# A change to a kernel

A Trainium2 kernel in Tile. Each change is traced through the code before it is run; then its result is given, and at the end why.

## The inputs

From the reference program:

~~~python
D_MODEL = 1024
BATCH = 1
SEQ = 1024
DEPTH = 2
GRID_W = 64
CTX_LEN = 256
BR_W = 512
D_A = BR_W
N_A = 64
H_A = D_A // N_A
R_DECAY = 64
R_ICLR = 64
GN_EPS = 64e-5
D_B = BR_W
CONV_K = 3
H_C = 4
DH_C = 64
DV_C = 2 * DH_C
D_QC = H_C * 2 * DH_C
D_C = H_C * DV_C
Q_BLOCK = 128
ROPE_BASE = 10000.0
N_BRANCH = 3
RMS_EPS = 1e-6
IN_WIDTHS = (D_A, D_A, D_A, R_DECAY, R_DECAY, R_ICLR, R_ICLR, D_A,
             D_B, D_B, D_B, D_B,
             D_QC, D_QC, D_C, D_C,
             N_BRANCH * D_MODEL)
N_IN = 4 * D_A + 2 * R_DECAY + 2 * R_ICLR + 4 * D_B + 2 * D_QC + 2 * D_C + N_BRANCH * D_MODEL
kernel_name = "hybrid_rwkv7_shortconv_diffattn_prefix_dit"
_drawn_inputs = setup_inputs
def setup_inputs(seed: int = 0) -> dict:
    key = jax.random.key(seed)
    ks = jax.random.split(key, 26)
    L, D = DEPTH, D_MODEL
    def nrm(k, shape, scale):
        return jax.random.normal(k, shape, jnp.float32) * scale
    return {
        "x": nrm(ks[0], (BATCH, SEQ, D), 1.0),
        "c": nrm(ks[1], (BATCH, D), 1.0),
        "ctx": nrm(ks[2], (BATCH, CTX_LEN, D), 1.0),
        "c_ctx": nrm(ks[3], (D,), 1.0),
        "w_mod": nrm(ks[4], (L, D, 3 * D), 0.5 * D ** -0.5),
        "b_mod": nrm(ks[5], (L, 3 * D), 0.02),
        "norm_g": 1.0 + nrm(ks[6], (L, D), 0.02),
        "w_in": nrm(ks[7], (L, D, N_IN), D ** -0.5),
        "decay_w0": jax.random.uniform(ks[8], (L, 2, D_A), jnp.float32, -5.0, 1.0),
        "decay_up": nrm(ks[9], (L, 2, R_DECAY, D_A), 0.1 * R_DECAY ** -0.5),
        "iclr_a0": nrm(ks[10], (L, 2, D_A), 0.5),
        "iclr_up": nrm(ks[11], (L, 2, R_ICLR, D_A), 0.1 * R_ICLR ** -0.5),
        "k_k": 0.85 + nrm(ks[12], (L, D_A), 0.05),
        "k_a": 1.0 + nrm(ks[13], (L, D_A), 0.05),
        "r_k": nrm(ks[14], (L, H_A, N_A), 0.1),
        "gn_g": 1.0 + nrm(ks[15], (L, D_A), 0.02),
        "gn_b": nrm(ks[16], (L, D_A), 0.02),
        "conv_w": nrm(ks[17], (L, CONV_K, D_B), CONV_K ** -0.5),
        "conv_b": nrm(ks[18], (L, D_B), 0.02),
        "qk_norm_g": 1.0 + nrm(ks[19], (L, 2, DH_C), 0.02),
        "lambda_qk": nrm(ks[20], (L, 4, DH_C), 0.1),
        "subln_g": 1.0 + nrm(ks[21], (L, DV_C), 0.02),
        "w_branch": nrm(ks[22], (L, N_BRANCH, BR_W, D), BR_W ** -0.5),
        "w_out": nrm(ks[23], (L, D, D), D ** -0.5),
    }
def setup_inputs(seed=0):
    import zlib
    import numpy as np
    out = dict(_drawn_inputs(seed))
    spreads = {}
    factors = {'norm_g': 4.55,
     'decay_up': 52.409,
     'iclr_up': 7.914,
     'k_k': 59.08,
     'k_a': 37.131,
     'gn_g': 64.0,
     'gn_b': 64.0,
     'conv_b': 43.564,
     'qk_norm_g': 26.201,
     'lambda_qk': 8.0,
     'subln_g': 64.0,
     'iclr_a0': 3.448}
    for name, (base, spread) in spreads.items():
        noise = np.random.default_rng([zlib.crc32(name.encode()), seed]).standard_normal(out[name].shape)
        drawn = base * np.exp(spread * noise) if base else spread * noise
        out[name] = __import__('jax').numpy.asarray(drawn.astype(out[name].dtype))
    for name, factor in factors.items():
        out[name] = (out[name] * factor).astype(out[name].dtype)
    return out
~~~

## The kernel

This version passes the check below. Parts that the changes do not touch are left out, as marked.

~~~python
import math
from contextlib import ExitStack
import concourse.bass as bass
import concourse.tile as tile
from concourse import mybir
from concourse._compat import with_exitstack
F32 = mybir.dt.float32
F32R = mybir.dt.float32r
I32 = mybir.dt.int32
AF = mybir.ActivationFunctionType
ALU = mybir.AluOpType
AX = mybir.AxisListType
PSUM = bass.MemoryType.PSUM
DRAM = bass.MemoryType.DRAM
NL = 2
T = 1280
TL = 1024
GROUPS = {True: [(0, 512), (512, 512), (1024, 256)], False: [(0, 512), (512, 512)]}
KAPPA = math.exp(-0.5)
FTH = 1
B_LW, B_KR, B_V, B_QD, B_KD, B_VD, B_UC, B_GZ, B_ZA, B_ZC, B_G = 0, 1, 5, 7, 9, 11, 13, 17, 21, 23, 25
V_W0, V_A0, V_KK, V_KA, V_RK, V_GG, V_GB, V_CW, V_CB, V_NG, V_BM, V_SG, NV = (
    0, 8, 16, 20, 24, 28, 32, 36, 48, 52, 60, 84, 85)
C_ID, C_BO, C_CM, C_MASK, C_ONE, C_SELB, C_SEL, C_E, C_J, NCONST = (
    0, 128, 256, 384, 512, 544, 672, 674, 930, 1058)
@with_exitstack
def tile_backbone(ctx: ExitStack, tc: tile.TileContext, xT_in, cond_in, w_mod, vecs, w_in, d_up, a_up,
                  qkg, lqk, w_br, w_out, consts, rope, out):
    nc = tc.nc
    te, ve, se, gp, dma = nc.tensor, nc.vector, nc.scalar, nc.gpsimd, nc.sync
    def pool(name, bufs=1, space=None, es=ctx):
        kw = {} if space is None else {"space": space}
        return es.enter_context(tc.tile_pool(name=name, bufs=bufs, **kw))
    const = pool("const")
# ... lines 35 to 40 left out
    def pj_tile():
        pjn[0] += 1
        return pjs[pjn[0] // 2 % len(pjs)].tile([128, 512], F32, tag="pj", name="pjt")
    cst = const.tile([128, NCONST], F32, name="cst")
# ... lines 45 to 51 left out
    jrev = cst[:, C_J:C_J + 128]
    sel2 = cst[:, C_SEL:C_SEL + 2]
    eye4 = cst[:, C_E:C_E + 256].rearrange("p (i m) -> p i m", m=8)
    eps = const.tile([128, 4], F32, name="eps")
    for i, v in enumerate((1e-6, 1e-12, 64e-5, 0.5)):
        ve.memset(eps[:, i:i + 1], v)
    rst = const.tile([128, 8, 64], F32, name="rst")
    ve.memset(rst, 1.0)
    ve.memset(rst[:, :, 0:1], 0.0)
    sc32 = const.tile([128, 8, 32], F32, name="sc32")
    ve.memset(sc32, 0.0)
    def dtile(shape, name):
        return dr.tile(shape, F32, name=name)
# ... lines 65 to 77 left out
    o_dr = [[dtile([128, T], f"o{l}_{h}") for h in range(4)] for l in range(NL)]
    hT = [None]
    def big_pair(nm, groups):
        tiles = {}
        for g, (t0, n) in enumerate(GROUPS[True]):
            if (t0, n) in groups:
                tiles[t0] = [big.tile([128, 8, n], F32R, tag=f"big{x}{g}", name=f"{nm}{x}{g}") for x in "hl"]
        return tiles
    def tok(tiles, k, t0, n):
        base = 0 if t0 < 512 else 512 if t0 < 1024 else 1024
        return tuple(t[:, k, t0 - base:t0 - base + n] for t in tiles[base])
    def split(hi, lo, src):
        se.copy(out=hi, in_=src)
        ve.tensor_tensor(out=lo, in0=src, in1=hi, op=ALU.subtract)
    def wblock(src, nk=8):
        res = []
        for q in range(nk // 4):
            raw = wp.tile([128, 4, 256], F32, tag="wraw", name="wraw", bufs=2)
            dma.dma_start(out=raw, in_=src[:, 4 * q:4 * q + 4, :])
            hi = wp.tile([128, 4, 256], F32R, tag="whi", name="whi", bufs=3)
            lo = wp.tile([128, 4, 256], F32R, tag="wlo", name="wlo", bufs=3)
            split(hi, lo, raw)
            res.append((hi, lo))
        return res
    def mm3(ps, terms):
        n = 3 * len(terms)
        c = 0
        for (sh, sl), (mh, ml) in terms:
            for a, b in ((sh, mh), (sh, ml), (sl, mh)):
                te.matmul(out=ps, lhsT=a, rhs=b, start=(c == 0), stop=(c == n - 1))
                c += 1
    def cm_group(w, j, mov, t0, n):
        ps = pj_tile()
        terms = []
        for k in range(4 * len(w)):
            hi, lo = w[k // 4]
            s = slice(128 * j, 128 * j + 128)
            terms.append(((hi[:, k % 4, s], lo[:, k % 4, s]),
                          tok(mov, k, t0, n) if isinstance(mov, dict) else
                          (mov[0][:, k, t0:t0 + n], mov[1][:, k, t0:t0 + n])))
        mm3(ps[:, :n], terms)
        return ps[:, :n]
    def cm_block(w, j, mov, groups, cb):
        for t0, n in groups:
            cb(cm_group(w, j, mov, t0, n), t0, n)
    def tm_block(w, pairs, cb, late=lambda f: f()):
        for i0 in pairs:
            ps = pj_tile().rearrange("p (e f) -> p e f", e=2)
            for e in range(2):
                t0 = (i0 + e) * 128
                terms = []
                for k in range(8):
                    hi, lo = w[k // 4]
                    terms.append((tok(hT[0], k, t0, 128),
                                  (hi[:, k % 4, :], lo[:, k % 4, :])))
                mm3(ps[:, e, :], terms)
            late(lambda ps=ps, i0=i0: cb(ps, i0))
    def rsqrt_to(o, src, scale, ei, tmp):
        se.activation(out=tmp, in_=src, func=AF.Ln, scale=scale, bias=0.0 if ei is None else eps[:, ei:ei + 1])
        se.activation(out=o, in_=tmp, func=AF.Exp, scale=-0.5)
    def newton(rs, x, scale, tmp):
        ve.tensor_tensor(out=tmp, in0=rs, in1=rs, op=ALU.mult)
        ve.scalar_tensor_tensor(out=tmp, in0=x, scalar=-0.5 * scale, in1=tmp, op0=ALU.mult, op1=ALU.mult)
        ve.scalar_tensor_tensor(out=rs, in0=tmp, scalar=1.5, in1=rs, op0=ALU.add, op1=ALU.mult)
    def rsqrt_small(o, x, tmp):
        ve.tensor_scalar(out=tmp.bitcast(I32), in0=x.bitcast(I32), scalar1=1, scalar2=None, op0=ALU.logical_shift_right)
        ve.tensor_scalar(out=o.bitcast(I32), in0=tmp.bitcast(I32), scalar1=-1.0, scalar2=float(0x5f3759df),
                         op0=ALU.mult, op1=ALU.add)
        for _ in range(3):
            newton(o, x, 1.0, tmp)
    ones_t = const.tile([128, 128], F32, name="ones_t")
    ve.memset(ones_t, 1.0)
    cond = const.tile([128, 8, 2], F32, name="cond")
    cth = const.tile([128, 8, 2], F32, name="cth")
    dma.dma_start(out=cond, in_=cond_in)
    se.activation(out=cth, in_=cond, func=AF.Tanh, scale=0.5)
    ve.tensor_scalar(out=cth, in0=cth, scalar1=0.5, scalar2=0.5, op0=ALU.mult, op1=ALU.add)
    ve.tensor_tensor(out=sc32[:, :, 0:2], in0=cth, in1=cond, op=ALU.mult)
    vec, modT, G, up, hv = [], [], [], [], []
    for l in range(NL):
        vec.append(small.tile([128, NV], F32, name=f"vec{l}"))
        dma.dma_start(out=vec[l], in_=vecs[l])
        modT.append(small.tile([128, 24, 2], F32, name=f"modT{l}"))
        G.append(small.tile([128, 8, 2], F32, name=f"G{l}"))
        hv.append(small.tile([128, NV], F32, name=f"hv{l}"))
        ve.tensor_scalar(out=hv[l], in0=vec[l], scalar1=0.5, scalar2=None, op0=ALU.mult)
    def mod_stage(l, blocks, tags=(("wm", 1),)):
        for x, b in enumerate(blocks):
            ps = pj_tile()
            tag, nb = tags[x % len(tags)]
            raw = wp.tile([128, 8, 128], F32, tag=tag, name="wm", bufs=nb)
            dma.dma_start(out=raw, in_=w_mod[l, b])
            for k in range(8):
                g = k % 4
                te.matmul(out=ps[32 * g:32 * g + 32, 0:128], lhsT=sc32[:, k, :], rhs=raw[:, k, :],
                          start=(k < 4), stop=(k >= 4), skip_group_check=True)
            mr = small.tile([128, 128], F32, tag="mr", name="mr", bufs=2)
            ve.tensor_copy(out=mr, in_=ps[:, 0:128])
            pm = pj_tile()
            te.matmul(out=pm[:, 0:2], lhsT=mr, rhs=sel2, start=True, stop=True)
            m = modT[l][:, b, :]
            ve.tensor_scalar(out=m, in0=pm[:, 0:2], scalar1=vec[l][:, V_BM + b:V_BM + b + 1], scalar2=None, op0=ALU.add)
            if 8 <= b < 16:
                ve.tensor_scalar(out=G[l][:, b - 8, :], in0=m, scalar1=1.0, scalar2=vec[l][:, V_NG + b - 8:V_NG + b - 7],
                                 op0=ALU.add, op1=ALU.mult)
            elif b >= 16:
                ve.tensor_scalar(out=m, in0=m, scalar1=0.5, scalar2=None, op0=ALU.mult)
    def norm_stage(l, xt, groups, sp, pps):
        for t0, n in groups:
            ci = 1 if t0 >= TL else 0
            ps = pps.tile([128, 512], F32, tag="st", name="st")
            for k in range(8):
                sq = sp.tile([128, 512], F32, tag="sq", name="sq", bufs=2)
                se.activation(out=sq[:, :n], in_=xt[k][:, t0:t0 + n], func=AF.Square)
                g = k % 4
                te.matmul(out=ps[32 * g:32 * g + 32, :n], lhsT=one32, rhs=sq[:, :n], start=(k < 4), stop=(k >= 4),
                          skip_group_check=True)
            st = sp.tile([128, 512], F32, tag="sts", name="sts", bufs=1)
            ve.tensor_copy(out=st[:, :n], in_=ps[:, :n])
            ps2 = pps.tile([128, 512], F32, tag="st", name="st")
            te.matmul(out=ps2[:, :n], lhsT=selb, rhs=st[:, :n], start=True, stop=True)
            rs = sp.tile([128, 512], F32, tag="rs", name="rs", bufs=1)
            ve.tensor_scalar(out=st[:, :n], in0=ps2[:, :n], scalar1=1.0 / 1024, scalar2=1e-6, op0=ALU.mult, op1=ALU.add)
            t = sp.tile([128, 512], F32, tag="ht", name="ht", bufs=2)
            rsqrt_to(rs[:, :n], st[:, :n], 1.0, None, t[:, :n])
            newton(rs[:, :n], st[:, :n], 1.0, t[:, :n])
            for k in range(8):
                t = sp.tile([128, 512], F32, tag="ht", name="ht", bufs=2)
                ve.scalar_tensor_tensor(out=t[:, :n], in0=xt[k][:, t0:t0 + n], scalar=G[l][:, k, ci:ci + 1],
                                        in1=rs[:, :n], op0=ALU.mult, op1=ALU.mult)
                sh = modT[l][:, k, ci:ci + 1]
                hi, lo = tok(hT[0], k, t0, n)
                se.activation(out=hi, in_=t[:, :n], func=AF.Identity, bias=sh)
                ve.scalar_tensor_tensor(out=lo, in0=t[:, :n], scalar=sh, in1=hi, op0=ALU.add, op1=ALU.subtract)
    lam = [None]
    dd_all = [None]
    def proj_stage(l, lowp, les):
        full = l < NL - 1
        gall, gq = GROUPS[True], GROUPS[full]
        tall = list(range(0, 10, 2))
        tq = tall if full else list(range(0, 8, 2))
        h_ = hT[0]
        es = ExitStack()
        p1 = pool("p1", es=es)
        ps = pool("p1s", bufs=2, space=PSUM, es=es)
        def t512(tag, bufs=2, n=512, dt=F32):
            return p1.tile([128, n], dt, tag=tag, name=tag, bufs=bufs)
        low = [[lowp.tile([128, T], F32R, tag=f"low{i}{d}", name=f"low{i}{d}") for d in range(2)] for i in range(2)]
        w = wblock(w_in[l, B_LW])
        for t0, n in [gall[y] for y in ((1, 2, 0) if l else (0, 1, 2))]:
            for i in range(2):
                p = cm_group(w, i, h_, t0, n)
                tl = lowp.tile([128, 512], F32, tag="tl", name="tl")
                se.activation(out=tl[:, :n], in_=p, func=AF.Copy if i else AF.Tanh)
                ll = lowp.tile([128, 512], F32R, tag="ll", name="ll")
                for d in range(2):
# ... lines 234 to 238 left out
        oka = p1.tile([128, 4], F32, tag="oka", name="oka")
        ve.tensor_scalar(out=oka, in0=hv[l][:, V_KA:V_KA + 4], scalar1=-1.0, scalar2=1.0, op0=ALU.mult, op1=ALU.add)
        def streams(pr, t0, n, uh, ul, ksb, kk, r):
            nc_ = n // 64
            for d in range(2):
                c0 = (1280 - t0 - n) // 64 if d else (0 if t0 >= TL else 4 + t0 // 64)
                rev = (lambda a: a[:, :n][:, ::-1]) if d else (lambda a: a[:, :n])
                c3 = lambda a: rev(a).rearrange("p (c t) -> p c t", t=64)
                f3 = lambda a: a[:, :n].rearrange("p (c t) -> p c t", t=64)
                tws = []
                for i, o in enumerate((V_W0, V_A0)):
                    pw = ps.tile([128, 512], F32, tag="pw", name="pw")
                    h = slice(64 * d, 64 * d + 64)
                    te.matmul(out=pw[:, :n], lhsT=uh[:, 2 * i + d, :], rhs=low[i][d][:, t0:t0 + n], start=True, stop=False)
                    te.matmul(out=pw[:, :n], lhsT=ul[h, 2 * i + d, :], rhs=low[i][d][h, t0:t0 + n], start=False, stop=True)
                    tw = t512(f"tw{i}", bufs=1)
                    c = o + 4 * d + pr
                    se.activation(out=tw[:, :n], in_=rev(pw), func=AF.Tanh, scale=0.5, bias=hv[l][:, c:c + 1])
                    tws.append(tw)
                tw, ta = tws
                se.activation(out=tw[:, :n], in_=tw[:, :n], func=AF.Identity, scale=0.5, bias=eps[:, 3:4])
                af = t512("af", bufs=1)
                se.activation(out=af[:, :n], in_=ta[:, :n], func=AF.Identity, scale=hv[l][:, V_KA + pr:V_KA + pr + 1],
                              bias=oka[:, pr:pr + 1])
                cs = t512("cs", bufs=1)
                ve.tensor_tensor_scan(out=cs[:, :n], data0=rst.rearrange("p c t -> p (c t)")[:, :n], data1=tw[:, :n],
                                      initial=0.0, op0=ALU.mult, op1=ALU.add)
                ce = p1.tile([128, 8, 65], F32, tag="ce", name="ce", bufs=1)
                gp.memset(ce[:, :, 0:1], 1.0)
                se.activation(out=ce[:, :nc_, 1:65], in_=f3(cs), func=AF.Exp, scale=-KAPPA)
                ic = t512("ic", bufs=1)
                se.activation(out=ic[:, :n], in_=cs[:, :n], func=AF.Exp, scale=KAPPA)
                gp.tensor_copy(out=dd_all[0][:, c0:c0 + nc_, 4 * d + pr], in_=ce[:, :nc_, 64])
                kr = p1.tile([128, 8, 2, 64], F32, tag="kr", name="kr", bufs=1)
                ve.scalar_tensor_tensor(out=kr[:, :nc_, 0, :], in0=c3(kk), scalar=-0.5, in1=ce[:, :nc_, 0:64],
                                        op0=ALU.mult, op1=ALU.mult)
                dst = kr_dr[l][c0:c0 + nc_, :, 4 * d + pr, :].rearrange("c p f -> p c f")
                if r is not None:
                    ve.tensor_tensor(out=kr[:, :nc_, 1, :], in0=c3(r), in1=ce[:, :nc_, 1:65], op=ALU.mult)
                    dma.dma_start(out=dst, in_=kr[:, :nc_].rearrange("p c s t -> p c (s t)"))
                else:
                    dma.dma_start(out=dst[:, :, 0:64], in_=kr[:, :nc_, 0, :])
                bk = p1.tile([128, 8, 2, 64], F32, tag="bkt", name="bkt", bufs=1)
# ... lines 282 to 291 left out
        for b in range(2):
            for pr in (2 * b, 2 * b + 1):
                w = wblock(w_in[l, B_KR + pr])
                uraw = wp.tile([128, 4, 128], F32, tag="wm", name="uraw", bufs=1)
# ... lines 296 to 300 left out
                uh = p1.tile([128, 4, 128], F32R, tag="uh", name="uh", bufs=1)
                ul = p1.tile([128, 4, 128], F32R, tag="ul", name="ul", bufs=1)
                split(uh, ul, uraw)
                bons[pr] = p1.tile([128, T], F32, tag="bon", name="bon", bufs=2)
                for t0, n in gall:
# ... lines 306 to 311 left out
                    pss = ps.tile([128, 512], F32, tag="st", name="st")
# ... lines 313 to 316 left out
                    ve.scalar_tensor_tensor(out=kk[:, :n], in0=ksb[:, :n], scalar=kkc, in1=rs[:, :n],
                                            op0=ALU.mult, op1=ALU.mult)
                    r = None
                    if full or t0 < TL:
                        p = cm_group(w, 1, h_, t0, n)
                        r = t512("r")
                        se.copy(out=r[:, :n], in_=p)
                        rk = t512("rk", bufs=1)
                        ve.scalar_tensor_tensor(out=rk[:, :n], in0=p, scalar=vec[l][:, V_RK + pr:V_RK + pr + 1],
                                                in1=ksb[:, :n], op0=ALU.mult, op1=ALU.mult)
                        pss = ps.tile([128, 512], F32, tag="st", name="st")
                        te.matmul(out=pss[:, :n], lhsT=bones, rhs=rk[:, :n], start=True, stop=True)
                        se.activation(out=bons[pr][:, t0:t0 + n], in_=pss[:, :n], func=AF.Copy, scale=0.5)
                    streams(pr, t0, n, uh, ul, ksb, kk, r)
                if pr % 2 == 0:
                    w = wblock(w_in[l, B_VD + pr // 2])
                    def cb_vd(p, i0):
                        vt = t512("r").rearrange("p (e f) -> p e f", e=2)
                        se.copy(out=vt, in_=p)
                        dma.dma_start(out=vd_dr[l][pr // 2][i0 * 128:i0 * 128 + 256, :].rearrange(
                            "(i p) f -> p i f", p=128), in_=vt)
                    tm_block(w, tall, cb_vd)
            w = wblock(w_in[l, B_V + b])
            for j in range(2):
                pr = 2 * b + j
                def cb_v(p, t0, n):
                    vcm = t512("r")
                    se.copy(out=vcm[:, :n], in_=p)
                    if full or t0 < TL:
                        bv = t512("ksb")
                        ve.tensor_tensor(out=bv[:, :n], in0=p, in1=bons[pr][:, t0:t0 + n], op=ALU.mult)
                        dma.dma_start(out=bv_dr[l][pr][:, t0:t0 + n], in_=bv[:, :n])
                    pt = ps.tile([128, 512], F32, tag="tr", name="tr")
                    for c in range(n // 128):
                        te.transpose(out=pt[:, 128 * c:128 * c + 128], in_=vcm[:, 128 * c:128 * c + 128], identity=ident)
                    src = pt
                    for d in range(2):
                        if d:
                            src = ps.tile([128, 512], F32, tag="tr", name="vrev")
                            te.matmul(out=src[:, :n], lhsT=jrev, rhs=vst[:, :n], start=True, stop=True)
                        vst = t512("kk")
                        se.copy(out=vst[:, :n], in_=src[:, :n])
                        for p_ in range(2):
# ... lines 360 to 364 left out
        les.close()
        es = ExitStack()
        p1 = pool("p1b", es=es)
        ps = pool("p1bs", bufs=2, space=PSUM, es=es)
        es.callback(pjs.pop)
        pjs.append(pool("pjb", bufs=2, space=PSUM, es=es))
        gq_sb = p1.tile([128, 2, 2, 64], F32, tag="gq", name="gq")
        cs_t = p1.tile([128, 2, 10, 64], F32, tag="rope", name="ropet")
        tab = p1.tile([128, 2, 2, 10, 64], F32, tag="tab", name="tab")
# ... lines 374 to 379 left out
        for s, (blk, tl, dst) in enumerate(((B_QD, tq, q_dr[l]), (B_KD, tall, k_dr[l]))):
            for b in range(2):
                w = wblock(w_in[l, blk + b])
                held = []
                def cb_qk(p, i0):
                    held.append((p, i0))
                    if len(held) == 2 or i0 == tl[-1]:
                        rot(held[:])
                        held.clear()
                def rot(ps_):
                    m = len(ps_)
                    ss, lr, rq = (p1.tile([128, 2, 8, 1], F32, tag=t, name=t, bufs=2) for t in ("ss", "lr", "rq"))
                    for x, (p, i0) in enumerate(ps_):
                        sq = t512("sq")
                        se.activation(out=sq, in_=p.rearrange("p e f -> p (e f)"), func=AF.Square)
                        ve.tensor_reduce(out=ss[:, x], in_=sq.rearrange("p (g d) -> p g d", d=64), axis=AX.X, op=ALU.add)
                    ve.tensor_scalar(out=ss[:, :m], in0=ss[:, :m], scalar1=1.0 / 64, scalar2=1e-6, op0=ALU.mult,
                                     op1=ALU.add)
                    rsqrt_small(rq[:, :m], ss[:, :m], lr[:, :m])
                    for x, (p, i0) in enumerate(ps_):
                        rot1(p, i0, rq[:, x])
                def rot1(p, i0, rq):
                    xn = t512("xn")
                    ve.tensor_tensor(out=xn.rearrange("p (g d) -> p g d", d=64),
                                     in0=p.rearrange("p e (g d) -> p (e g) d", d=64),
                                     in1=rq.to_broadcast([128, 8, 64]), op=ALU.mult)
                    x4 = xn.rearrange("p (e g d) -> p e g d", e=2, d=64)
                    m1 = t512("m1")
                    m2 = t512("m2")
                    for o, e in ((m1, 0), (m2, 1)):
                        tb_ = tab[:, s, e, i0:i0 + 2, :].unsqueeze(2).to_broadcast([128, 2, 4, 64])
                        ve.tensor_tensor(out=o.rearrange("p (e g d) -> p e g d", e=2, d=64), in0=x4, in1=tb_,
                                         op=ALU.mult)
                    ro = t512("ro")
                    j3 = lambda a: a.rearrange("p (g j f) -> p g j f", j=2, f=16)
                    ve.tensor_tensor(out=j3(ro), in0=j3(m1), in1=j3(m2)[:, :, ::-1, :], op=ALU.add)
                    pt = ps.tile([128, 2, 2, 128], F32, tag="tr", name="tr")
                    for hh in range(2):
                        for e in range(2):
                            te.transpose(out=pt[:, hh, e, :], in_=ro[:, 256 * e + 128 * hh:256 * e + 128 * hh + 128],
                                         identity=ident)
                    qt = p1.tile([128, 2, 256], F32, tag="qt", name="qt", bufs=2)
                    se.copy(out=qt, in_=pt.rearrange("p h e t -> p h (e t)"))
                    for hh in range(2):
                        dma.dma_start(out=dst[2 * b + hh][:, i0 * 128:i0 * 128 + 256], in_=qt[:, hh, :])
                tm_block(w, tl, cb_qk)
        es.close()
        es = ExitStack()
        p1 = pool("p1c", es=es)
        es.callback(pjs.pop)
        pjs.append(pool("pjc", bufs=2, space=PSUM, es=es))
        mods = [(l, b) for b in range(16, 24)] + [(l + 1, b) for b in range(16) if l < NL - 1]
        def mod_next():
            if mods:
                m, mb_ = mods.pop(0)
                mod_stage(m, [mb_])
        hvl = hv[l]
        def off(t0):
            return t0 + 1 if t0 < TL else t0 + 3
        for pr in range(4):
            cu = p1.tile([128, T + 4], F32, tag="cu", name="cu", bufs=2)
            cv = p1.tile([128, T], F32, tag="cv", name="cv", bufs=2)
# ... lines 442 to 444 left out
            for t0, n in gq:
                u = t512("u")
                se.copy(out=u[:, :n], in_=cm_group(w, 0, h_, t0, n))
                ve.tensor_tensor(out=cu[:, off(t0):off(t0) + n], in0=cm_group(w, 1, h_, t0, n), in1=u[:, :n],
                                 op=ALU.mult)
                mod_next()
            cw = [hvl[:, V_CW + 4 * i + pr:V_CW + 4 * i + pr + 1] for i in range(3)]
            cb = hvl[:, V_CB + pr:V_CB + pr + 1]
            for t0, n in gq:
                o = off(t0)
                d = cv[:, t0:t0 + n]
                se.activation(out=d, in_=cu[:, o:o + n], func=AF.Identity, scale=cw[1], bias=cb)
                ve.scalar_tensor_tensor(out=d, in0=cu[:, o - 1:o - 1 + n], scalar=cw[0], in1=d, op0=ALU.mult, op1=ALU.add)
                ve.scalar_tensor_tensor(out=d, in0=cu[:, o + 1:o + 1 + n], scalar=cw[2], in1=d, op0=ALU.mult, op1=ALU.add)
            w = wblock(w_in[l, B_GZ + pr])
            for t0, n in gq:
                d = cv[:, t0:t0 + n]
                ve.tensor_tensor(out=d, in0=cm_group(w, 0, h_, t0, n), in1=d, op=ALU.mult)
                p = cm_group(w, 1, h_, t0, n)
                th = t512("th")
                se.activation(out=th[:, :n], in_=p, func=AF.Tanh, scale=0.5)
                ve.scalar_tensor_tensor(out=th[:, :n], in0=th[:, :n], scalar=1.0, in1=p, op0=ALU.add, op1=ALU.mult)
                ve.tensor_tensor(out=d, in0=th[:, :n], in1=d, op=ALU.mult)
                dma.dma_start(out=y_dr[l][pr][:, t0:t0 + n], in_=d)
                mod_next()
        es.close()
    def rwkv_stage(l):
        full = l < NL - 1
        es = ExitStack()
        rp = pool("rp", es=es)
        pre = pool("pre", bufs=2, space=PSUM, es=es)
        chn = pool("chn", bufs=1, space=PSUM, es=es)
        units = [(d, pr, p) for d in range(2) for pr in range(4) for p in range(2)]
        f8 = lambda a: a.rearrange("p d a v -> p (d a) v")
        def prep(c):
            y = full or c >= 4
            ny = 128 if y else 64
            kr = rp.tile([128, 8, 128], F32, tag="kr", name="kr", bufs=3)
            bkT = rp.tile([128, 8, 128], F32, tag="bkT", name="bkT", bufs=1)
            uv = rp.tile([128, 2, 2, 4, 64], F32, tag="uv", name="uv", bufs=2)
            dma.dma_start(out=bkT, in_=bk_dr[l][c])
            dma.dma_start(out=kr[:, :, 0:ny], in_=kr_dr[l][c, :, :, 0:ny])
            fw = 1024 + 64 * c if c < 4 else 64 * c - 256
            bw = 128 * ((1216 - 64 * c) // 128) + 64 * (c % 2)
            for d, row in enumerate((fw, bw)):
# ... lines 490 to 492 left out
            mb = rp.tile([128, 2, 2, 4, 128], F32, tag="mb", name="mb", bufs=3)
            mk = mask[:, 0:ny].unsqueeze(1).to_broadcast([128, 4, ny])
            for d in range(2):
                for p in range(2):
                    pa = pre.tile([128, 4, 128], F32, tag="pre", name="pa")
                    s = slice(64 * p, 64 * p + 64)
                    for pr in range(4):
                        te.matmul(out=pa[:, pr, 0:ny], lhsT=bkT[s, 4 * d + pr, :], rhs=kr[s, 4 * d + pr, 0:ny],
                                  start=True, stop=True)
                    ve.tensor_tensor(out=mb[:, d, p, :, 0:ny], in0=pa[:, :, 0:ny], in1=mk, op=ALU.mult)
            dg = rp.tile([128, 2, 4, 32], F32, tag="dg", name="dg", bufs=1)
# ... lines 504 to 507 left out
            bk = rp.tile([128, 2, 4, 128], F32, tag="bk", name="bk", bufs=2)
            for d in range(2):
                pt = pre.tile([128, 4, 128], F32, tag="pre", name="pt")
                for pr in range(4):
                    te.transpose(out=pt[:, pr, :], in_=bkT[:, 4 * d + pr, :], identity=ident)
                se.copy(out=bk[:, d], in_=pt)
            atf = rp.tile([128, 8, 132], F32, tag="at", name="at", bufs=1)
# ... lines 515 to 519 left out
            R = rp.tile([128, 32, 8], F32, tag="R", name="R", bufs=1)
            P = rp.tile([128, 4 * 7 * 28], F32, tag="P", name="P", bufs=1)
            t4 = rp.tile([128, 8, 4, 4], F32, tag="t4", name="t4", bufs=1)
# ... lines 523 to 525 left out
            def view(a, b, c):
                return P[:, 0:a * b * c].rearrange("p (a b c) -> p a b c", b=b, c=c)
            for i in (2, 1, 0):
                n = 4 - i
# ... lines 530 to 533 left out
            for b in range(7, -1, -1):
                i0, i1 = 4 * b, 4 * b + 4
                nm, n = 7 - b, 28 - 4 * b
                if n:
                    pv = view(4, nm, n)
                    ve.tensor_tensor(out=pv, in0=at[:, i1:32, i0:i1].rearrange("p j i -> p i j").unsqueeze(2)
                                     .to_broadcast([128, 4, nm, n]),
                                     in1=R[:, i1:32, b + 1:8].rearrange("p j m -> p m j").unsqueeze(1)
                                     .to_broadcast([128, 4, nm, n]), op=ALU.mult)
                    ve.tensor_reduce(out=R[:, i0:i1, b + 1:8], in_=pv, axis=AX.X, op=ALU.add)
                pv = view(4, nm + 1, 4)
                ve.tensor_tensor(out=pv, in0=t4[:, b].unsqueeze(2).to_broadcast([128, 4, nm + 1, 4]),
                                 in1=R[:, i0:i1, b:8].rearrange("p k m -> p m k").unsqueeze(1)
                                 .to_broadcast([128, 4, nm + 1, 4]), op=ALU.mult)
                ve.tensor_reduce(out=R[:, i0:i1, b:8], in_=pv, axis=AX.X, op=ALU.add)
            tt = rp.tile([128, 8, 32], F32, tag="tt", name="tt", bufs=2)
            ve.transpose(out=tt.rearrange("p u (m x) -> p m u x", x=4), in_=R.rearrange("p i m -> p m i"))
            return y, kr, mb, bk, uv, tt
        def chain(c, st, S, yst):
            y, kr, mb, bk, uv, tt = st
            half = [slice(64 * p, 64 * p + 64) for p in range(2)]
            X = chn.tile([128, 2, 4, 64], F32, tag="X", name="X")
            for d, pr, p in units:
                te.matmul(out=X[half[1 - p], d, pr, :], lhsT=mb[half[p], d, p, pr, 0:64], rhs=uv[half[p], d, p, pr, :],
                          start=(d == 0 and pr == 0), stop=False, skip_group_check=True)
            for d, pr, p in units:
                te.matmul(out=X[half[1 - p], d, pr, :], lhsT=kr[half[p], 4 * d + pr, 0:64], rhs=S[half[p], d, pr, :],
                          start=False, stop=False, skip_group_check=True)
            U = chn.tile([128, 2, 4, 64], F32, tag="U", name="U")
            for q in range(2):
                x1 = rp.tile([128, 2, 4, 64], F32, tag="xs", name="xs", bufs=1)
# ... lines 565 to 580 left out
            D = chn.tile([128, 2, 4, 64], F32, tag="D", name="D")
# ... lines 582 to 584 left out
            Sn = rp.tile([128, 2, 4, 64], F32, tag="S", name="S", bufs=2)
# ... lines 586 to 588 left out
            if y:
                Y = chn.tile([128, 2, 4, 64], F32, tag="Y", name="Y")
# ... lines 591 to 603 left out
        S = rp.tile([128, 2, 4, 64], F32, tag="S", name="S", bufs=2)
        ve.memset(S, 0.0)
        sts = [prep(0), prep(1)]
        for c in range(20):
            if c % 2 == 0:
                yst = rp.tile([128, 2, 4, 128], F32, tag="yst", name="yst", bufs=1)
            S = chain(c, sts.pop(0), S, yst)
# ... lines 611 to 613 left out
    def z_stage(l, sp):
        gq = GROUPS[l < NL - 1]
        for blk, dst in ((B_ZA, za_dr[l]), (B_ZC, zc_dr[l])):
            for b in range(2):
                w = wblock(w_in[l, blk + b])
                for j in range(2):
                    def cb_z(p, t0, n):
                        th = sp.tile([128, 512], F32, tag="fth", name="fth", bufs=FTH)
                        se.activation(out=th[:, :n], in_=p, func=AF.Tanh, scale=0.5)
                        ve.scalar_tensor_tensor(out=th[:, :n], in0=th[:, :n], scalar=1.0, in1=p, op0=ALU.add,
                                                op1=ALU.mult)
                        dma.dma_start(out=dst[2 * b + j][:, t0:t0 + n], in_=th[:, :n])
                    cm_block(w, j, hT[0], gq, cb_z)
    def g_stage(l, sp):
        gq = GROUPS[l < NL - 1]
        for i in range(3):
            for b in range(4):
                w = wblock(w_in[l, B_G + 4 * i + b])
                for j in range(2):
                    def cb_g(p, t0, n):
                        th = sp.tile([128, 512], F32, tag="fth", name="fth", bufs=FTH)
                        se.activation(out=th[:, :n], in_=p, func=AF.Tanh, scale=0.5)
                        dma.dma_start(out=th_dr[l][i][2 * b + j][:, t0:t0 + n], in_=th[:, :n])
                    cm_block(w, j, hT[0], gq, cb_g)
    def attn_stage(l):
# ... lines 639 to 644 left out
        lq = ap.tile([128, 4, 64], F32, tag="lq", name="lq")
        lm = ap.tile([128, 4], F32, tag="lm", name="lm")
# ... lines 647 to 651 left out
        ve.tensor_tensor(out=lm[:, 2:3], in0=lm[:, 1:2], in1=lm[:, 0:1], op=ALU.subtract)
        ve.tensor_scalar(out=lm[:, 3:4], in0=lm[:, 2:3], scalar1=-lam_init, scalar2=None, op0=ALU.add)
        nlam = lm[:, 3:4]
        for h in range(4):
            kd = []
            for c in range(2):
                raw = ap.tile([128, T], F32, tag="araw", name="araw", bufs=1)
                for e in range(2):
                    dma.dma_start(out=raw[64 * e:64 * e + 64, :], in_=k_dr[l][h][64 * c:64 * c + 64, :])
                kh = ap.tile([128, T], F32R, tag=f"kh{c}", name="kh")
                kl = ap.tile([128, T], F32R, tag=f"kl{c}", name="kl")
                split(kh, kl, raw)
                kd.append((kh, kl))
            vh = ap.tile([128, 10, 128], F32R, tag="vh", name="vh")
            vl = ap.tile([128, 10, 128], F32R, tag="vl", name="vl")
            raw = ap.tile([128, 10, 128], F32, tag="araw", name="araw", bufs=1)
# ... lines 668 to 670 left out
            for qb in range(5 if full else 4):
# ... lines 672 to 676 left out
                qraw = ap.tile([128, 2, 256], F32, tag="qraw", name="qraw", bufs=1)
# ... lines 678 to 680 left out
                qs = ap.tile([128, 2, 256], F32R, tag="qs", name="qs", bufs=2)
                se.copy(out=qs, in_=qraw)
                ve.tensor_tensor(out=qs[64:128], in0=qraw[64:128], in1=qs[64:128], op=ALU.subtract)
                ath = ap.tile([128, 10, 256], F32R, tag="ath", name="ath", bufs=1)
                atl = ap.tile([128, 10, 256], F32R, tag="atl", name="atl", bufs=1)
                for e in range(2):
                    ex, sm = [], []
                    for c in range(2):
                        mx = ap.tile([128, 4], F32, tag="mx", name="mx", bufs=4)
                        tiles = []
                        for x0, (c0, n) in enumerate(chunks):
                            s = pss.tile([128, 512], F32, tag="s", name="s")
# ... lines 693 to 701 left out
                        p = ap.tile([128, T], F32, tag=f"p{c}", name="p", bufs=2 - c)
                        sums = ap.tile([128, 4], F32, tag="sums", name="sums", bufs=4)
# ... lines 704 to 716 left out
                    for k0 in range(0, nkt, 4):
                        m = min(4, nkt - k0)
                        pt = pst.tile([128, 4, 128], F32, tag="at", name="at")
# ... lines 720 to 725 left out
                po = pst.tile([128, 256], F32, tag="at", name="o")
                mm3(po, [((vh[:, kt0 + k, :], vl[:, kt0 + k, :]), (ath[:, k, :], atl[:, k, :])) for k in range(nkt)])
                y = ap.tile([128, 256], F32, tag="oy", name="oy", bufs=1)
# ... lines 729 to 731 left out
    def branch_stage(l, mg):
# ... lines 733 to 739 left out
        sgc = bp.tile([128, 1], F32, tag="sgc", name="sgc")
        ve.tensor_scalar(out=sgc, in0=hv[l][:, V_SG:V_SG + 1], scalar1=1.0 - lam_init, scalar2=None, op0=ALU.mult)
        def rt(tag, bufs=2):
            return bp.tile([128, 4, 512], F32, tag=tag, name=tag, bufs=bufs)
        def y_a(yh, yl, t0, n, o):
# ... lines 745 to 747 left out
            for pr in range(4):
                ve.tensor_tensor(out=a[:, pr, :n], in0=a[:, pr, :n], in1=b[:, pr, :n], op=ALU.add)
                pc = pps.tile([128, 512], F32, tag="st", name="pc")
# ... lines 751 to 753 left out
                pv = pps.tile([128, 512], F32, tag="st", name="st")
# ... lines 755 to 757 left out
            for pr in range(4):
                bv, za = (bp.tile([128, 512], F32, tag=t, name=t, bufs=2) for t in ("rbv", "rza"))
# ... lines 760 to 768 left out
        def y_b(yh, yl, t0, n, o):
            for pr in range(4):
                a = bp.tile([128, 512], F32, tag="rza", name="rza", bufs=2)
                dma.dma_start(out=a[:, :n], in_=y_dr[l][pr][:, t0:t0 + n])
                split(yh[:, pr, o:o + n], yl[:, pr, o:o + n], a[:, :n])
        def y_c(yh, yl, t0, n, o):
            a, b = rt("ra", 1), rt("rb", 1)
            for h in range(4):
                dma.dma_start(out=a[:, h, :n], in_=o_dr[l][h][:, t0:t0 + n])
                se.activation(out=b[:, h, :n], in_=a[:, h, :n], func=AF.Square)
                pv = pps.tile([128, 512], F32, tag="st", name="st")
# ... lines 780 to 782 left out
            for h in range(4):
                zc = bp.tile([128, 512], F32, tag="rza", name="rza", bufs=2)
# ... lines 785 to 791 left out
        def ystep(p0, pn, n_, i):
            yh = bp.tile([128, 4, 512], F32R, tag="yh", name="yh", bufs=2)
            yl = bp.tile([128, 4, 512], F32R, tag="yl", name="yl", bufs=2)
            ysrc[i](yh, yl, p0, pn, 0)
            return yh, yl
        ys = ystep(*steps[0])
        acc = None
        for x, (p0, pn, n_, i) in enumerate(steps):
            nxt = ystep(*steps[x + 1]) if x + 1 < len(steps) else None
            if n_ == 0:
                acc = bp.tile([128, 8, 512], F32, tag="acc", name="acc", bufs=1)
            for b in range(4):
                w = wblock(w_br[l, i, b], nk=4)
                for j in range(2):
                    db = 2 * b + j
                    th = bp.tile([128, 512], F32, tag="th", name="th", bufs=2)
                    dma.dma_start(out=th[:, :pn], in_=th_dr[l][i][db][:, p0:p0 + pn])
                    def cb(p, t0, n):
                        tn = th[:, t0:t0 + n]
                        if n_ == 0:
                            ve.scalar_tensor_tensor(out=acc[:, db, t0:t0 + n], in0=tn, scalar=1.0, in1=p,
                                                    op0=ALU.add, op1=ALU.mult)
                            return
                        ve.scalar_tensor_tensor(out=tn, in0=tn, scalar=1.0, in1=p, op0=ALU.add, op1=ALU.mult)
                        (gp if pn == 256 else ve).tensor_tensor(out=acc[:, db, t0:t0 + n], in0=tn,
                                                                in1=acc[:, db, t0:t0 + n], op=ALU.add)
                        if n_ == 2:
                            split(*tok(mg, db, p0 + t0, n), acc[:, db, t0:t0 + n])
# ... lines 820 to 822 left out
    def out_stage(l, mg, xn, groups, op):
        full = l < NL - 1
        for b in range(4):
            w = wblock(w_out[l, b])
            for j in range(2):
                db = 2 * b + j
                for t0, n in groups:
                    xr = op.tile([128, 512], F32, tag="xr", name="xr", bufs=2)
# ... lines 831 to 842 left out
    xt = xp.tile([128, 8, T], F32, tag="x", name="x0")
# ... lines 844 to 850 left out
    for l in range(NL):
        dd_all[0] = small.tile([128, 20, 8], F32, tag="dd", name="dd")
# ... lines 853 to 868 left out
        if l < NL - 1:
            xp = pool(f"xp{l + 1}", es=es2)
            xn = xp.tile([128, 8, T], F32, tag="x", name=f"x{l + 1}")
# ... lines 872 to 881 left out
_UNITS = ([12, 13] + [u for p in range(4) for u in (4 + p, p)] + list(range(8, 12)) + list(range(34, 46))
          + [u for p in range(4) for u in (26 + p, 22 + p)] + [u for p in range(4) for u in (18 + p, 30 + p)]
          + list(range(14, 18)) + list(range(46, 74)))
def _layout(inputs):
# ... lines 886 to 922 left out
    col = np.tile(np.arange(64), rows).astype(f)
# ... lines 924 to 933 left out
_INS = ["xT", "cond", "w_mod", "vecs", "w_in", "d_up", "a_up", "qkg", "lqk", "w_br", "w_out", "consts", "rope"]
def kernel(**inputs):
# ... lines 936 to 943 left out
    for name in _INS:
        a = laid[name]
        arrays[f"in_{name}_dram"] = a
        args.append(nc.dram_tensor(f"in_{name}_dram", a.shape, _mybir.dt.from_np(a.dtype), kind="ExternalInput").ap())
    args.append(nc.dram_tensor("out_0_dram", (8, 128, TL), F32, kind="ExternalOutput").ap())
# ... lines 949 to 954 left out
~~~

## The check

Each version is built for the chip and then run in the instruction-level simulator with its race detector on. The run must end, and the outputs must be finite and agree with the reference within bounds. A version can fail by a data race, a semaphore race, a deadlock, NaN or inf, wrong values, a read of memory that it has not written, or a refusal by the build. The simulator fills memory that was never written with NaN and refuses most reads of bytes that still belong to an earlier tile. Tile gives a tile its slot at its first write; tiles of one tag take their slots in the order in which the code first writes them, while other ready work may be reordered; a deadlock over slots is found when the kernel is built.

## Change 1, to the kernel above

~~~diff
--- before.py
+++ after.py
@@ -18,6 +18,7 @@
 GROUPS = {True: [(0, 512), (512, 512), (1024, 256)], False: [(0, 512), (512, 512)]}
 KAPPA = math.exp(-0.5)
 FTH = 1
+QKD = 1
 B_LW, B_KR, B_V, B_QD, B_KD, B_VD, B_UC, B_GZ, B_ZA, B_ZC, B_G = 0, 1, 5, 7, 9, 11, 13, 17, 21, 23, 25
 V_W0, V_A0, V_KK, V_KA, V_RK, V_GG, V_GB, V_CW, V_CB, V_NG, V_BM, V_SG, NV = (
     0, 8, 16, 20, 24, 28, 32, 36, 48, 52, 60, 84, 85)
@@ -99,13 +100,27 @@
             split(hi, lo, raw)
             res.append((hi, lo))
         return res
+    late = []
+    def defer(f, n=1):
+        late.append([n, f])
+    def run_late(ins=None):
+        due = []
+        for e in late[:]:
+            e[0] -= 1
+            if ins is None or e[0] <= 0:
+                due.append(e[1])
+                late.remove(e)
+        for f in due:
+            with tc.issue_after(ins) if ins is not None else ExitStack():
+                f()
     def mm3(ps, terms):
         n = 3 * len(terms)
         c = 0
         for (sh, sl), (mh, ml) in terms:
             for a, b in ((sh, mh), (sh, ml), (sl, mh)):
-                te.matmul(out=ps, lhsT=a, rhs=b, start=(c == 0), stop=(c == n - 1))
+                i = te.matmul(out=ps, lhsT=a, rhs=b, start=(c == 0), stop=(c == n - 1))
                 c += 1
+        return i.ins
     def cm_group(w, j, mov, t0, n):
         ps = pj_tile()
         terms = []
@@ -115,12 +130,12 @@
             terms.append(((hi[:, k % 4, s], lo[:, k % 4, s]),
                           tok(mov, k, t0, n) if isinstance(mov, dict) else
                           (mov[0][:, k, t0:t0 + n], mov[1][:, k, t0:t0 + n])))
-        mm3(ps[:, :n], terms)
+        run_late(mm3(ps[:, :n], terms))
         return ps[:, :n]
     def cm_block(w, j, mov, groups, cb):
         for t0, n in groups:
             cb(cm_group(w, j, mov, t0, n), t0, n)
-    def tm_block(w, pairs, cb, late=lambda f: f()):
+    def tm_block(w, pairs, cb):
         for i0 in pairs:
             ps = pj_tile().rearrange("p (e f) -> p e f", e=2)
             for e in range(2):
@@ -130,8 +145,9 @@
                     hi, lo = w[k // 4]
                     terms.append((tok(hT[0], k, t0, 128),
                                   (hi[:, k % 4, :], lo[:, k % 4, :])))
-                mm3(ps[:, e, :], terms)
-            late(lambda ps=ps, i0=i0: cb(ps, i0))
+                i = mm3(ps[:, e, :], terms)
+            run_late(i)
+            cb(ps, i0)
     def rsqrt_to(o, src, scale, ei, tmp):
         se.activation(out=tmp, in_=src, func=AF.Ln, scale=scale, bias=0.0 if ei is None else eps[:, ei:ei + 1])
         se.activation(out=o, in_=tmp, func=AF.Exp, scale=-0.5)
@@ -161,7 +177,7 @@
         G.append(small.tile([128, 8, 2], F32, name=f"G{l}"))
         hv.append(small.tile([128, NV], F32, name=f"hv{l}"))
         ve.tensor_scalar(out=hv[l], in0=vec[l], scalar1=0.5, scalar2=None, op0=ALU.mult)
-    def mod_stage(l, blocks, tags=(("wm", 1),)):
+    def mod_stage(l, blocks, tags=(("wm", 1),), behind=False):
         for x, b in enumerate(blocks):
             ps = pj_tile()
             tag, nb = tags[x % len(tags)]
@@ -173,15 +189,20 @@
                           start=(k < 4), stop=(k >= 4), skip_group_check=True)
             mr = small.tile([128, 128], F32, tag="mr", name="mr", bufs=2)
             ve.tensor_copy(out=mr, in_=ps[:, 0:128])
-            pm = pj_tile()
-            te.matmul(out=pm[:, 0:2], lhsT=mr, rhs=sel2, start=True, stop=True)
-            m = modT[l][:, b, :]
-            ve.tensor_scalar(out=m, in0=pm[:, 0:2], scalar1=vec[l][:, V_BM + b:V_BM + b + 1], scalar2=None, op0=ALU.add)
-            if 8 <= b < 16:
-                ve.tensor_scalar(out=G[l][:, b - 8, :], in0=m, scalar1=1.0, scalar2=vec[l][:, V_NG + b - 8:V_NG + b - 7],
-                                 op0=ALU.add, op1=ALU.mult)
-            elif b >= 16:
-                ve.tensor_scalar(out=m, in0=m, scalar1=0.5, scalar2=None, op0=ALU.mult)
+            def fold(b=b, ps=ps, mr=mr):
+                pm = ps[:, 128:130]
+                te.matmul(out=pm, lhsT=mr, rhs=sel2, start=True, stop=True)
+                m = modT[l][:, b, :]
+                ve.tensor_scalar(out=m, in0=pm, scalar1=vec[l][:, V_BM + b:V_BM + b + 1], scalar2=None, op0=ALU.add)
+                if 8 <= b < 16:
+                    ve.tensor_scalar(out=G[l][:, b - 8, :], in0=m, scalar1=1.0,
+                                     scalar2=vec[l][:, V_NG + b - 8:V_NG + b - 7], op0=ALU.add, op1=ALU.mult)
+                elif b >= 16:
+                    ve.tensor_scalar(out=m, in0=m, scalar1=0.5, scalar2=None, op0=ALU.mult)
+            if behind:
+                defer(fold)
+            else:
+                fold()
     def norm_stage(l, xt, groups, sp, pps):
         for t0, n in groups:
             ci = 1 if t0 >= TL else 0
@@ -410,9 +431,11 @@
                         tb_ = tab[:, s, e, i0:i0 + 2, :].unsqueeze(2).to_broadcast([128, 2, 4, 64])
                         ve.tensor_tensor(out=o.rearrange("p (e g d) -> p e g d", e=2, d=64), in0=x4, in1=tb_,
                                          op=ALU.mult)
-                    ro = t512("ro")
+                    ro = t512("ro", bufs=4)
                     j3 = lambda a: a.rearrange("p (g j f) -> p g j f", j=2, f=16)
                     ve.tensor_tensor(out=j3(ro), in0=j3(m1), in1=j3(m2)[:, :, ::-1, :], op=ALU.add)
+                    defer(lambda: turn(ro, i0, dst, b), QKD)
+                def turn(ro, i0, dst, b):
                     pt = ps.tile([128, 2, 2, 128], F32, tag="tr", name="tr")
                     for hh in range(2):
                         for e in range(2):
@@ -423,6 +446,7 @@
                     for hh in range(2):
                         dma.dma_start(out=dst[2 * b + hh][:, i0 * 128:i0 * 128 + 256], in_=qt[:, hh, :])
                 tm_block(w, tl, cb_qk)
+        run_late()
         es.close()
         es = ExitStack()
         p1 = pool("p1c", es=es)
@@ -432,7 +456,7 @@
         def mod_next():
             if mods:
                 m, mb_ = mods.pop(0)
-                mod_stage(m, [mb_])
+                mod_stage(m, [mb_], behind=True)
         hvl = hv[l]
         def off(t0):
             return t0 + 1 if t0 < TL else t0 + 3
@@ -467,6 +491,7 @@
                 ve.tensor_tensor(out=d, in0=th[:, :n], in1=d, op=ALU.mult)
                 dma.dma_start(out=y_dr[l][pr][:, t0:t0 + n], in_=d)
                 mod_next()
+        run_late()
         es.close()
     def rwkv_stage(l):
         full = l < NL - 1
~~~

### Trace

1. Hunks in order.
 - `QKD = 1` is a new constant.
 - `late`, `defer` and `run_late` form a Python queue of closures. Due ones are emitted under `tc.issue_after(ins)`.
 - `mm3` returns its last matmul, `i.ins`.
 - `cm_group` and `tm_block` call `run_late` after their matmuls. `tm_block` then calls `cb(ps, i0)` and loses its `late` argument.
 - `mod_stage` takes one `pj` tile instead of two. Its fold writes `ps[:, 128:130]` and may be deferred.
 - `ro` goes to 4 buffers, and the transposes, `qt` copy and stores move into `turn`, deferred.
 - `run_late()` is added before the closing of `p1b` and of `p1c`, and `mod_next` passes `behind=True`.

2. Queue counting. `defer(f, 1)` stores `[1, f]`. The next `run_late(ins)` lowers it to 0, so `e[0] <= 0` holds and f runs once after the next finished group. `run_late()` with None takes every entry. Iteration is over a copy, `late[:]`, so the removals skip nothing. The queue itself works as written.

3. Is the fold legal in the bank of its source? `ps` is [128, 512] F32, which is 2 KiB, one bank. The eight partial matmuls write columns 0:128, and `ve.tensor_copy(out=mr, in_=ps[:, 0:128])` reads them. The fold then writes columns 128:130 with `start=True`. The Trainium skill's PSUM page says that such a matmul clears written bits over the bank and the quadrants it writes, not data; columns 0:128 have already been consumed through `mr`, which is the fold's own `lhsT`. The fold cannot precede that copy. VectorE then reads `pm`, which the fold has written. This access closes.

4. Can the fold's closure take a wrong block? `def fold(b=b, ps=ps, mr=mr)` binds the loop values as defaults, while `l` and `m` belong to the `mod_stage` call or to `fold` itself. In `p1c`, a trip makes two `cm_group` calls and then `mod_next()`. The fold runs after the first group of the next trip, so at most one `mr` of 2 and one `pj` tile is held over. For l=0 there are 4 × (3 + 3) = 24 calls for 8 + 16 = 24 mods; for l=1 there are 16 calls for 8 mods. At l=0 the final `run_late()` flushes the last fold before `es.close()`; at l=1 the last fold has already run after a later group. All modulation columns get written.

5. Slots in `p1b`. `cb_qk` collects two PSUM tiles and calls `rot`, which makes up to two `ro` tiles and defers two turns. Both run after the next group of matmuls. That group needs a `pj` slot whose older readers are the squares and the `xn` multiplies, and neither waits on a transpose. Four `ro` buffers hold the two pending tiles and the two next ones. No slot cycle appears from the printed lines; the pool sizes in lines 35 to 40 are left out.

6. Which values does the deferred turn see? The line is `defer(lambda: turn(ro, i0, dst, b), QKD)`. `ro` and `i0` are locals of that one `rot1` call, so each lambda keeps its own. `dst` and `b` are not parameters of `rot1`; they are variables of `proj_stage`, from `for s, (blk, tl, dst) in enumerate(...)` and `for b in range(2)`. The lambda's arguments are evaluated when it is called. Passing them on to `turn` fixes them only at that later moment. Does a call ever happen after the loop has advanced?

7. First trips at l=0, s=0, b=0, with `tl = [0, 2, 4, 6, 8]`. After the groups for 0 and 2, `rot` defers turns 0 and 2. The group for 4 finishes and `run_late(i)` runs them with `dst = q_dr[0]` and b=0, which is right. After the group for 6, `rot` defers 4 and 6, and they run after the group for 8, still with b=0. Then `cb_qk` for 8 meets `i0 == tl[-1]` and defers turn 8. `tm_block` returns with that entry still queued; no flush stands between blocks.

8. The boundary. `b` becomes 1, new weights load, and the first group of the new block finishes. `run_late(i)` now calls the lambda with b=1. The store `dma.dma_start(out=dst[2 * b + hh][:, i0 * 128:i0 * 128 + 256], ...)` goes to `q_dr[0][2]` and `q_dr[0][3]`, columns 1024:1280, instead of heads 0 and 1.

9. The remaining boundaries. The tail of q at b=1 runs after the first group of s=1, b=0, so `dst = k_dr[0]`, b=0: query data lands in `k_dr[0][0]` and `[1]`, columns 1024:1280. The tail of k at b=0 runs with b=1 and lands in `k_dr[0][2]` and `[3]`. The tail of k at b=1 is flushed by `run_late()` with the loop variables still at k and 1, so it is correct and overwrites the previous one.

10. Balance of writes at l=0. `q_dr[0][0]` and `q_dr[0][1]` receive pairs 0, 2, 4 and 6, which is columns 0:1024. Nothing printed ever stores columns 1024:1280 there. `k_dr[0][0]` and `[1]` hold query data in those columns, and `q_dr[0][2]` and `[3]` hold heads 0 and 1's queries. At l=1, q has four pairs, so turns 4 and 6 are both misplaced and columns 512:1024 of `q_dr[1][0]` and `[1]` stay unwritten.

11. Are the unwritten bytes read? `for qb in range(5 if full else 4)` with `qraw` of 256 columns makes qb=4 cover the fifth pair at l=0. The load lines 678 to 680 are left out, but five blocks of 256 make the whole T = 1280, and q is otherwise produced only by `turn`. At l=1, four blocks cover 0:1024, including the missing 512:1024. `k_dr` is plainly loaded over all T, so the wrong key data is consumed too.

12. Weighing. The fold, the slots and the PSUM reuse hold. The late-bound `dst` and `b` are certain on every schedule, since this happens in Python while the kernel is traced. The first consumer is attention at head 0 of layer 0. Its wrong keys alone would give wrong values, but the query block with no writer is a read of never-written DRAM, which the simulator fills with NaN. The forecast is a failure by reading memory never written; a report of the same defect as NaN is the close second, and plain wrong values the third.

Verdict before the run: it reads memory that it has not written, or goes out of bounds (chance of passing: 3 in 100).

### Result

The version produced NaN or inf.

~~~text
NonfiniteError: q0_0_108 has 16384 nan elements, 100%
~~~

## Trying a fix

Steps 6 and 10 found it: the late read of `dst` and `b` leaves columns 1024:1280 of `q_dr[0][0]`, likely `q0_0_108`, unwritten. The 16384 NaN elements match one 64 by 256 load. The repair must bind both values when the turn is deferred.

~~~diff
--- before.py
+++ after.py
@@ -435,5 +435,5 @@
                     j3 = lambda a: a.rearrange("p (g j f) -> p g j f", j=2, f=16)
                     ve.tensor_tensor(out=j3(ro), in0=j3(m1), in1=j3(m2)[:, :, ::-1, :], op=ALU.add)
-                    defer(lambda: turn(ro, i0, dst, b), QKD)
+                    defer(lambda dst=dst, b=b: turn(ro, i0, dst, b), QKD)
                 def turn(ro, i0, dst, b):
                     pt = ps.tile([128, 2, 2, 128], F32, tag="tr", name="tr")
~~~

The defaults are evaluated inside `rot1`, while its own block is current, so every tail turn stores to its own tensor and heads, at both layers. `run_late` calls the closure without arguments, so the defaults stand. Tile counts and the order of emission are unchanged, and the failing version already got through the build. What remains is a fault hidden behind the NaN, such as a race or wrong values from the deferred fold; steps 3 and 4 make that unlikely. Chance of passing: 93 in 100.

The patched version passed the check.

The run confirms the cure: with `dst` and `b` bound at the defer, the check passes, though the patched version was not run on a chip. The patch adds no order and gives up nothing of the change: turns and folds stay deferred. No other place needs mending, since `fold` already binds `b`, `ps` and `mr`. That the NaN count is one 64 by 256 load is a guess at left-out lines 678 to 680. That `q0_0_108` is `q_dr[0][0]` is inferred from the printed names of `o_dr`, `f"o{l}_{h}"`, since the lines that make `q_dr` are left out too.

## Why change 1 failed

The rule comes from the language of the code: a Python closure looks up an enclosing variable when it runs, not when it is made. A default argument is evaluated when the closure is made, and so keeps the value of that moment.

Before the change, the default `late=lambda f: f()` in `tm_block` ran each callback at once, while `dst` and `b` still held.

On a chip (not run) the stores would go to the same wrong addresses: stale DRAM would be read as queries, and `k_dr[0][0]` would hold query data. That is harm without any checker.

The trace in hindsight. The cause was reached exactly. Step 6 put the question and step 8 decided it by running the block boundary with b=1. The message came as a NaN count rather than a refused read, a form that step 12 had placed second. Recounted: 24 calls against 24 mods at layer 0, 16 against 8 at layer 1; turns 4 and 6 at layer 1 leave 512:1024 unwritten for heads 0 and 1. Step 11 rested on left-out load lines, and step 12's first consumer was a guess; the tensor named in the message supports both. Since the patched version passes with the fold, the slots and the four `ro` buffers unchanged, steps 3 to 5 hold in the simulator.

To carry over. When work that ran at once is deferred through a closure, check each captured name: if the enclosing function can rebind it before the queue runs, as a loop does with its variable, and the work needs the earlier value, bind it at the defer or flush the queue before the rebinding. Trace the last item of each block across the boundary.
